# A change to a kernel

A Trainium2 kernel in Tile. Each change is traced through the code before it is run; then its result is given, and at the end why.

## The reference

~~~python
import numpy as np
def setup_inputs():
    batch, heads, seq, dim = 8, 8, 512, 64
    return {
        "q": np.random.randn(batch, heads, seq, dim).astype(np.float32),
        "k": np.random.randn(batch, heads, seq, dim).astype(np.float32),
    }
def reference(q: np.ndarray, k: np.ndarray) -> np.ndarray:
    scale = 1.0 / np.sqrt(q.shape[-1])
    return (np.einsum('bhqd,bhkd->bhqk', q, k) * scale).astype(np.float32)
import numpy as _np_drawn
_drawn = setup_inputs
def setup_inputs():
    _np_drawn.random.seed(56809997)
    return _drawn()
~~~

## The kernel

This version passes the check below.

~~~python
import concourse.bass as bass
import concourse.tile as tile
from concourse import bass_utils, mybir
def kernel_body(
    tc: tile.TileContext,
    q: bass.AP,
    k: bass.AP,
    out: bass.AP,
):
    nc = tc.nc
    B, H, S, D = q.shape
    scale = 1.0 / (D ** 0.5)
    P = 128
    Q = 32
    UNITS = B // 2
    G = H // 2
    M = P // (2 * H)
    R = S // M
    J = R // 2
    RO = 8
    U = S // RO
    JJ = J // RO
    ALL = 2 * B
    f32 = mybir.dt.float32
    bf16 = mybir.dt.bfloat16
    mult = mybir.AluOpType.mult
    names = ["ready", "zeroed", "pe", "next0", "next1", "act0", "act1", "dve0", "dve1"]
    sem = {name: nc.alloc_semaphore(name) for name in names}
    load_sems = [nc.alloc_semaphore(f"load{n}") for n in range(2 * UNITS)]
    halves = [load_sems[0], nc.alloc_semaphore("load0b")]
    store_sems = [nc.alloc_semaphore(f"store{n}") for n in range(3)]
    q_r = q.rearrange("(v b) (x s h) (m j) d -> v (s h m) (b x) (j d)", b=2, x=2, s=2, j=R)
    k_r = k.rearrange("(v b) (x s h) (m j) d -> v (s h m) (b x) (j d)", b=2, x=2, s=2, j=R)
    k_0 = k.rearrange("(v b) (x s h) (m j) d -> v b (s h m) x (j d)", b=2, x=2, s=2, m=Q)[0]
    out_r = out.rearrange("(v b) (x s h) (u i) k -> v s b (h u) x (i k)", b=2, x=2, s=2, i=RO)
    bigs = [nc.alloc_sbuf_tensor(f"big{n}", [P, 2, RO, S], f32)[:] for n in range(3)]
    xb = nc.alloc_sbuf_tensor("xb", [P, 2 * UNITS, J, D, 2], bf16)[:]
    kT = nc.alloc_sbuf_tensor("kT", [P, 2 * G, S], bf16)[:]
    qz = nc.alloc_sbuf_tensor("qz", [P, 2 * G, RO, P], bf16)[:]
    ps = nc.alloc_psum_tensor("ps", [P, RO, S], f32)[:]
    xw = xb.rearrange("p n w d e -> p n (w d e)").bitcast(f32).rearrange(
        "p n (w d) -> p n w d", d=D)
    kw = kT.bitcast(f32)
    qw = qz.bitcast(f32)
    def xf(v):
        return bigs[(0, 1, 2, 1)[v]].rearrange("p x i k -> p (x i k)").rearrange(
            "p (x s c) -> p x s c", x=2, s=2)
    def store_buffer(g):
        return bigs[(0, 2, 1)[g % 3]]
    def rows(v, x):
        return (k_r, q_r)[x][v]
    def load(v, x):
        nc.sync.dma_start(out=xf(v)[:, x].rearrange("p s c -> p (s c)"), in_=rows(v, x)
                          ).then_inc(load_sems[2 * v + x], 16)
    for s, queue in enumerate((nc.sync, nc.scalar)):
        first_load = queue.dma_start(
            out=xf(0)[:, 0, s].rearrange("p (x c) -> p x c", x=2), in_=k_0[s]
        ).then_inc(halves[s], 16)
        tc.no_tile_sem_insts.add(first_load.ins.name)
    tc.close()
    tc.compile()
    groups = [(0, 2, "dve"), (2, 3, "act"), (5, 3, "act")]
    share = {"act": 4, "dve": 2}
    for n in range(1, 2 * (UNITS - 1)):
        load(n // 2, n % 2)
    nc.sync.sem_inc(sem["next0"], 1)
    for x in range(2):
        nc.sync.wait_ge(sem["ready"], 3 + x)
        load(UNITS - 1, x)
    for g in range(ALL):
        for who in ("act", "dve"):
            nc.sync.wait_ge(sem[f"{who}{g // 2 % 2}"], share[who] * (g % 2 + 1))
        nc.sync.dma_start(out=out_r[g // 4, g // 2 % 2, g % 2],
                          in_=store_buffer(g).rearrange("p x i k -> p x (i k)")
                          ).then_inc(store_sems[g % 3], 16)
        for later in ((1, 2) if g == 0 else (g + 2,)):
            if later < ALL:
                if later < 3:
                    nc.sync.wait_ge(sem["ready"], 4 + 2 * later)
                else:
                    nc.sync.wait_ge(store_sems[later % 3], later // 3 * 16)
                nc.sync.sem_inc(sem[f"next{later // 2 % 2}"], 1)
    for n in range(3):
        nc.sync.wait_ge(store_sems[n], 16 * len(range(n, ALL, 3)))
    for v in range(UNITS):
        for x in range(2):
            if v or x:
                nc.gpsimd.wait_ge(load_sems[2 * v + x], 16)
            for s in range(2):
                if v == x == 0:
                    nc.gpsimd.wait_ge(halves[s], 16)
                src = xf(v)[:, x, s]
                dst = xb[:, 2 * v + x]
                if x == 0:
                    src = src.rearrange("p (w e d) -> p w e d", e=2, d=D)
                    dst = dst[:, s * J // 2:(s + 1) * J // 2].rearrange("p w d e -> p w e d")
                else:
                    src = src.rearrange("p (jj e i d) -> p jj e i d", e=2, i=RO, d=D)
                    dst = dst.rearrange("p (i jj) d e -> p jj e i d", i=RO)[
                        :, s * JJ // 2:(s + 1) * JJ // 2]
                cast = nc.gpsimd.tensor_copy(out=dst, in_=src)
            cast.then_inc(sem["ready"], 1)
    pe = nc.tensor
    waits, signals = {}, []
    for i, rows_, who in groups:
        waits[i] = (who, [w for _, _, w in groups[:groups.index((i, rows_, who)) + 1]].count(who))
        signals.append(i + rows_ - 1)
    per_half = {who: count // 2 for who, count in share.items()}
    takes = {(0, 3): ("next", 2), (1, 3): ("dve", 2 * share["dve"]), (1, 6): ("act", 2 * share["act"])}
    pe.wait_ge(sem["zeroed"], 2)
    with pe.Fori(0, ALL // 4):
        for t in range(4):
            two, r = divmod(t, 2)
            for x in range(2):
                before = (2 * t + x - 1) % 8
                for i in range(RO):
                    if i in waits:
                        who, count = waits[i]
                        pe.wait_ge(sem[f"{who}{before // 4}"], before % 4 * per_half[who] + count)
                    elif x == 0 and i == 1:
                        pe.wait_ge(sem[f"next{two}"], r + 1)
                    ins = pe.matmul(out=ps[:, i], lhsT=qz[:, 2 * t + x, i], rhs=kT[:, 2 * t + x],
                                    start=True, stop=True)
                    if i in signals:
                        ins.then_inc(sem["pe"], 1)
                    elif r == 1 and (x, i) in takes:
                        name, count = takes[x, i]
                        ins.then_inc(sem[f"{name}{1 - two}"], -count)
    def turn_keys(b, y):
        s = b % 2 * 2 * Q
        out = kw[2 * y * Q:2 * (y + 1) * Q, b % 2 * G:(b % 2 + 1) * G]
        if b < 2:
            out = out.rearrange("d g (m w) -> d g w m", m=Q)
        else:
            out = out.rearrange("d g (m w) -> d w m g", w=J)
        return nc.vector.transpose(
            out=out,
            in_=xw[s:s + 2 * Q, b // 2 * 2, :, y * Q:(y + 1) * Q])
    def turn_queries(b, y, h):
        s = (b % 2 * 2 + h) * Q
        d = (2 * y + h) * Q
        return nc.vector.transpose(
            out=qw[d:d + Q, b % 2 * G:(b % 2 + 1) * G, :, h * Q:(h + 1) * Q].rearrange(
                "d g i (m jj) -> d i jj m g", jj=JJ),
            in_=xw[s:s + Q, b // 2 * 2 + 1, :, y * Q:(y + 1) * Q].rearrange(
                "p (i jj) d -> p i jj d", i=RO))
    def steps(b):
        nc.vector.wait_ge(sem["ready"], b // 2 * 2 + 1)
        yield turn_keys(b, 0)
        yield turn_keys(b, 1)
        nc.vector.wait_ge(sem["ready"], b // 2 * 2 + 2)
        for y in range(2):
            for h in range(2):
                yield turn_queries(b, y, h)
    nc.vector.memset(qz, 0.0).then_inc(sem["zeroed"], 1)
    nc.vector.wait_ge(sem["zeroed"], 1)
    given = [("act1", 2 * share["act"]), ("dve1", 2 * share["dve"]), ("next1", 2)]
    for n, last in enumerate(steps(0)):
        if n < len(given):
            last.then_inc(sem[given[n][0]], given[n][1])
    last.then_inc(sem["zeroed"], 1)
    coming = iter(())
    count = 0
    for g in range(ALL):
        for x in range(2):
            for i, rows_, who in groups:
                count += 1
                engine = nc.scalar if who == "act" else nc.vector
                engine.wait_ge(sem["pe"], count)
                o, src = store_buffer(g)[:, x, i:i + rows_], ps[:, i:i + rows_]
                if who == "act":
                    freed = engine.mul(out=o, in_=src, mul=scale)
                else:
                    freed = engine.tensor_scalar(out=o, in0=src, scalar1=scale, scalar2=None,
                                                 op0=mult)
                freed.then_inc(sem[f"{who}{g // 2 % 2}"], 1)
            if x == 0 and g % 2 == 0 and g // 2 + 1 < 2 * UNITS:
                coming = steps(g // 2 + 1)
            for _ in range(2 if (g % 2, x) != (1, 1) else 0):
                next(coming, None)
_INS = ['q', 'k']
_OUTS = [((8, 8, 512, 512), 'float32')]
def kernel(**inputs):
    import numpy as _np
    import concourse.bacc as _bacc
    import concourse.tile as _tile
    from concourse import mybir as _mybir
    from concourse.bass_utils import run_bass_kernel_spmd as _run
    nc = _bacc.Bacc("TRN2", target_bir_lowering=False, num_devices=1)
    arrays, args = {}, []
    for name in _INS:
        a = _np.ascontiguousarray(inputs[name])
        if a.dtype.kind in "iu":
            a = a.astype(_np.int64)
        arrays[f"in_{name}_dram"] = a
        args.append(nc.dram_tensor(f"in_{name}_dram", a.shape, _mybir.dt.from_np(a.dtype), kind="ExternalInput").ap())
    for i, (shape, dtype) in enumerate(_OUTS):
        dt = _mybir.dt.from_np(_np.dtype(dtype))
        args.append(nc.dram_tensor(f"out_{i}_dram", shape, dt, kind="ExternalOutput").ap())
    with _tile.TileContext(nc) as tc:
        kernel_body(tc, *args)
    r = _run(nc, [arrays], core_ids=[0])
    got = tuple(r.results[0][f"out_{i}_dram"] for i in range(len(_OUTS)))
    return got[0]
~~~

## The check

Each version is built for the chip and then run in the instruction-level simulator with its race detector on. The run must end, and the outputs must be finite and agree with the reference within bounds. A version can fail by a data race, a semaphore race, a deadlock, NaN or inf, wrong values, a read of memory that it has not written, or a refusal by the build. The simulator fills memory that was never written with NaN and refuses most reads of bytes that still belong to an earlier tile. Tile gives a tile its slot at its first write; tiles of one tag take their slots in the order in which the code first writes them, while other ready work may be reordered; a deadlock over slots is found when the kernel is built.

## Change 1, to the kernel above

~~~diff
--- before.py
+++ after.py
@@ -18,23 +18,24 @@
     R = S // M
     J = R // 2
     RO = 8
-    U = S // RO
     JJ = J // RO
+    W = 4
     ALL = 2 * B
+    SETS = 2 * UNITS
+    SLOTS = UNITS - 1
     f32 = mybir.dt.float32
     bf16 = mybir.dt.bfloat16
-    mult = mybir.AluOpType.mult
-    names = ["ready", "zeroed", "pe", "next0", "next1", "act0", "act1", "dve0", "dve1"]
+    names = ["ready", "zeroed", "turned", "pe", "out", "act0", "act1", "freed0", "freed1", "set0", "set1"]
     sem = {name: nc.alloc_semaphore(name) for name in names}
     load_sems = [nc.alloc_semaphore(f"load{n}") for n in range(2 * UNITS)]
     halves = [load_sems[0], nc.alloc_semaphore("load0b")]
-    store_sems = [nc.alloc_semaphore(f"store{n}") for n in range(3)]
+    store_sems = [nc.alloc_semaphore(f"store{n}") for n in range(UNITS)]
     q_r = q.rearrange("(v b) (x s h) (m j) d -> v (s h m) (b x) (j d)", b=2, x=2, s=2, j=R)
     k_r = k.rearrange("(v b) (x s h) (m j) d -> v (s h m) (b x) (j d)", b=2, x=2, s=2, j=R)
     k_0 = k.rearrange("(v b) (x s h) (m j) d -> v b (s h m) x (j d)", b=2, x=2, s=2, m=Q)[0]
     out_r = out.rearrange("(v b) (x s h) (u i) k -> v s b (h u) x (i k)", b=2, x=2, s=2, i=RO)
-    bigs = [nc.alloc_sbuf_tensor(f"big{n}", [P, 2, RO, S], f32)[:] for n in range(3)]
-    xb = nc.alloc_sbuf_tensor("xb", [P, 2 * UNITS, J, D, 2], bf16)[:]
+    bigs = [nc.alloc_sbuf_tensor(f"big{n}", [P, 2, RO, S], f32)[:] for n in range(UNITS)]
+    xb = nc.alloc_sbuf_tensor("xb", [P, 2 * SLOTS, J, D, 2], bf16)[:]
     kT = nc.alloc_sbuf_tensor("kT", [P, 2 * G, S], bf16)[:]
     qz = nc.alloc_sbuf_tensor("qz", [P, 2 * G, RO, P], bf16)[:]
     ps = nc.alloc_psum_tensor("ps", [P, RO, S], f32)[:]
@@ -43,15 +44,9 @@
     kw = kT.bitcast(f32)
     qw = qz.bitcast(f32)
     def xf(v):
-        return bigs[(0, 1, 2, 1)[v]].rearrange("p x i k -> p (x i k)").rearrange(
-            "p (x s c) -> p x s c", x=2, s=2)
-    def store_buffer(g):
-        return bigs[(0, 2, 1)[g % 3]]
-    def rows(v, x):
-        return (k_r, q_r)[x][v]
-    def load(v, x):
-        nc.sync.dma_start(out=xf(v)[:, x].rearrange("p s c -> p (s c)"), in_=rows(v, x)
-                          ).then_inc(load_sems[2 * v + x], 16)
+        return bigs[v].rearrange("p x i k -> p (x i k)").rearrange("p (x s c) -> p x s c", x=2, s=2)
+    def slot(v, x):
+        return v % SLOTS * 2 + x
     for s, queue in enumerate((nc.sync, nc.scalar)):
         first_load = queue.dma_start(
             out=xf(0)[:, 0, s].rearrange("p (x c) -> p x c", x=2), in_=k_0[s]
@@ -59,30 +54,23 @@
         tc.no_tile_sem_insts.add(first_load.ins.name)
     tc.close()
     tc.compile()
-    groups = [(0, 2, "dve"), (2, 3, "act"), (5, 3, "act")]
-    share = {"act": 4, "dve": 2}
-    for n in range(1, 2 * (UNITS - 1)):
-        load(n // 2, n % 2)
-    nc.sync.sem_inc(sem["next0"], 1)
-    for x in range(2):
-        nc.sync.wait_ge(sem["ready"], 3 + x)
-        load(UNITS - 1, x)
+    for n in range(1, 2 * UNITS):
+        v, x = divmod(n, 2)
+        nc.sync.dma_start(out=xf(v)[:, x].rearrange("p s c -> p (s c)"), in_=(k_r, q_r)[x][v]
+                          ).then_inc(load_sems[n], 16)
     for g in range(ALL):
-        for who in ("act", "dve"):
-            nc.sync.wait_ge(sem[f"{who}{g // 2 % 2}"], share[who] * (g % 2 + 1))
+        nc.sync.wait_ge(sem["out"], g + 1)
+        if g < ALL - 1:
+            nc.sync.sem_inc(sem[f"freed{g // 2 % 2}"], 1)
         nc.sync.dma_start(out=out_r[g // 4, g // 2 % 2, g % 2],
-                          in_=store_buffer(g).rearrange("p x i k -> p x (i k)")
-                          ).then_inc(store_sems[g % 3], 16)
-        for later in ((1, 2) if g == 0 else (g + 2,)):
-            if later < ALL:
-                if later < 3:
-                    nc.sync.wait_ge(sem["ready"], 4 + 2 * later)
-                else:
-                    nc.sync.wait_ge(store_sems[later % 3], later // 3 * 16)
-                nc.sync.sem_inc(sem[f"next{later // 2 % 2}"], 1)
-    for n in range(3):
-        nc.sync.wait_ge(store_sems[n], 16 * len(range(n, ALL, 3)))
+                          in_=bigs[g % UNITS].rearrange("p x i k -> p x (i k)")
+                          ).then_inc(store_sems[g % UNITS], 16)
+    for n in range(UNITS):
+        nc.sync.wait_ge(store_sems[n], 16)
     for v in range(UNITS):
+        if v == SLOTS:
+            nc.gpsimd.wait_ge(sem["turned"], 1)
+            nc.gpsimd.sem_inc(sem["set1"], 1)
         for x in range(2):
             if v or x:
                 nc.gpsimd.wait_ge(load_sems[2 * v + x], 16)
@@ -90,7 +78,7 @@
                 if v == x == 0:
                     nc.gpsimd.wait_ge(halves[s], 16)
                 src = xf(v)[:, x, s]
-                dst = xb[:, 2 * v + x]
+                dst = xb[:, slot(v, x)]
                 if x == 0:
                     src = src.rearrange("p (w e d) -> p w e d", e=2, d=D)
                     dst = dst[:, s * J // 2:(s + 1) * J // 2].rearrange("p w d e -> p w e d")
@@ -100,32 +88,42 @@
                         :, s * JJ // 2:(s + 1) * JJ // 2]
                 cast = nc.gpsimd.tensor_copy(out=dst, in_=src)
             cast.then_inc(sem["ready"], 1)
+        nc.gpsimd.wait_ge(sem["ready"], 2 * v + 2)
+        nc.gpsimd.sem_inc(store_sems[v], 16)
     pe = nc.tensor
-    waits, signals = {}, []
-    for i, rows_, who in groups:
-        waits[i] = (who, [w for _, _, w in groups[:groups.index((i, rows_, who)) + 1]].count(who))
-        signals.append(i + rows_ - 1)
-    per_half = {who: count // 2 for who, count in share.items()}
-    takes = {(0, 3): ("next", 2), (1, 3): ("dve", 2 * share["dve"]), (1, 6): ("act", 2 * share["act"])}
-    pe.wait_ge(sem["zeroed"], 2)
+    pe.wait_ge(sem["set0"], 1)
     with pe.Fori(0, ALL // 4):
         for t in range(4):
             two, r = divmod(t, 2)
+            was = (t + 3) % 4
+            waits = {(0, 0): (f"act{was // 2}", was % 2 * 3 + 3), (0, 1): (f"store{t}", 16),
+                     (0, W): (f"freed{was // 2}", was % 2 + 1),
+                     (1, 0): (f"act{two}", 3 * r + 1), (1, W): (f"act{two}", 3 * r + 2)}
+            takes = {(1, 1): (f"store{t}", 16)}
+            if r == 0:
+                takes |= {(0, 5): (f"act{1 - two}", 6), (0, 6): (f"freed{1 - two}", 2),
+                          (1, 2): (f"set{two}", 1)}
+            else:
+                waits[1, 6] = (f"set{1 - two}", 1)
+            every = sem | {f"store{n}": store_sems[n] for n in range(UNITS)}
             for x in range(2):
-                before = (2 * t + x - 1) % 8
                 for i in range(RO):
-                    if i in waits:
-                        who, count = waits[i]
-                        pe.wait_ge(sem[f"{who}{before // 4}"], before % 4 * per_half[who] + count)
-                    elif x == 0 and i == 1:
-                        pe.wait_ge(sem[f"next{two}"], r + 1)
+                    if (x, i) in waits:
+                        name, count = waits[x, i]
+                        pe.wait_ge(every[name], count)
                     ins = pe.matmul(out=ps[:, i], lhsT=qz[:, 2 * t + x, i], rhs=kT[:, 2 * t + x],
                                     start=True, stop=True)
-                    if i in signals:
+                    if i % W == W - 1:
                         ins.then_inc(sem["pe"], 1)
-                    elif r == 1 and (x, i) in takes:
+                    elif (x, i) in takes:
                         name, count = takes[x, i]
-                        ins.then_inc(sem[f"{name}{1 - two}"], -count)
+                        ins.then_inc(every[name], -count)
+    for g in range(ALL):
+        for n in range(4):
+            x, i = n // 2, n % 2 * W
+            nc.scalar.wait_ge(sem["pe"], 4 * g + n + 1)
+            freed = nc.scalar.mul(out=bigs[g % UNITS][:, x, i:i + W], in_=ps[:, i:i + W], mul=scale)
+            freed.then_inc(sem["out" if n == 3 else f"act{g // 2 % 2}"], 1)
     def turn_keys(b, y):
         s = b % 2 * 2 * Q
         out = kw[2 * y * Q:2 * (y + 1) * Q, b % 2 * G:(b % 2 + 1) * G]
@@ -134,50 +132,33 @@
         else:
             out = out.rearrange("d g (m w) -> d w m g", w=J)
         return nc.vector.transpose(
-            out=out,
-            in_=xw[s:s + 2 * Q, b // 2 * 2, :, y * Q:(y + 1) * Q])
+            out=out, in_=xw[s:s + 2 * Q, slot(b // 2, 0), :, y * Q:(y + 1) * Q])
     def turn_queries(b, y, h):
         s = (b % 2 * 2 + h) * Q
         d = (2 * y + h) * Q
         return nc.vector.transpose(
             out=qw[d:d + Q, b % 2 * G:(b % 2 + 1) * G, :, h * Q:(h + 1) * Q].rearrange(
                 "d g i (m jj) -> d i jj m g", jj=JJ),
-            in_=xw[s:s + Q, b // 2 * 2 + 1, :, y * Q:(y + 1) * Q].rearrange(
+            in_=xw[s:s + Q, slot(b // 2, 1), :, y * Q:(y + 1) * Q].rearrange(
                 "p (i jj) d -> p i jj d", i=RO))
-    def steps(b):
-        nc.vector.wait_ge(sem["ready"], b // 2 * 2 + 1)
-        yield turn_keys(b, 0)
-        yield turn_keys(b, 1)
-        nc.vector.wait_ge(sem["ready"], b // 2 * 2 + 2)
+    nc.vector.memset(qz, 0.0).then_inc(sem["zeroed"], 1)
+    nc.vector.wait_ge(sem["zeroed"], 1)
+    for b in range(SETS):
+        if b >= 2:
+            nc.vector.wait_ge(sem["pe"], 8 * (b - 1))
+        if b % 2 == 0:
+            nc.vector.wait_ge(sem["ready"], b + 1)
+        for y in range(2):
+            last = turn_keys(b, y)
+            if b == 0:
+                last.then_inc(sem[("act1", "freed1")[y]], (6, 2)[y])
+        if b % 2 == 0:
+            nc.vector.wait_ge(sem["ready"], b + 2)
         for y in range(2):
             for h in range(2):
-                yield turn_queries(b, y, h)
-    nc.vector.memset(qz, 0.0).then_inc(sem["zeroed"], 1)
-    nc.vector.wait_ge(sem["zeroed"], 1)
-    given = [("act1", 2 * share["act"]), ("dve1", 2 * share["dve"]), ("next1", 2)]
-    for n, last in enumerate(steps(0)):
-        if n < len(given):
-            last.then_inc(sem[given[n][0]], given[n][1])
-    last.then_inc(sem["zeroed"], 1)
-    coming = iter(())
-    count = 0
-    for g in range(ALL):
-        for x in range(2):
-            for i, rows_, who in groups:
-                count += 1
-                engine = nc.scalar if who == "act" else nc.vector
-                engine.wait_ge(sem["pe"], count)
-                o, src = store_buffer(g)[:, x, i:i + rows_], ps[:, i:i + rows_]
-                if who == "act":
-                    freed = engine.mul(out=o, in_=src, mul=scale)
-                else:
-                    freed = engine.tensor_scalar(out=o, in0=src, scalar1=scale, scalar2=None,
-                                                 op0=mult)
-                freed.then_inc(sem[f"{who}{g // 2 % 2}"], 1)
-            if x == 0 and g % 2 == 0 and g // 2 + 1 < 2 * UNITS:
-                coming = steps(g // 2 + 1)
-            for _ in range(2 if (g % 2, x) != (1, 1) else 0):
-                next(coming, None)
+                last = turn_queries(b, y, h)
+        last.then_inc(sem["turned" if b == 1 else f"set{b % 2}"], 1)
+    nc.vector.sem_inc(sem["set0"], 1)
 _INS = ['q', 'k']
 _OUTS = [((8, 8, 512, 512), 'float32')]
 def kernel(**inputs):
~~~

### Trace

1. The diff, in order.
 - Constants: `U` and `mult` go; `W=4`, `SETS=8`, `SLOTS=3` come.
 - Semaphores: `next*`/`dve*` go; `turned`, `out`, `freed0/1`, `set0/1` come; there are four store semaphores.
 - SBUF: `bigs` goes from 3 to 4 and `xb` from 8 slots to 6, with `slot(v, x)`.
 - Sync: all loads are issued at once; stores are gated by `out`, and `freed*` is raised.
 - GpSimd: waits for `turned` before v=3, raises `set1`, and raises `store_sems[v]` by 16.
 - PE: a new table of waits and takes, with `pe` raised at i=3 and i=7.
 - ACT: evacuates all PSUM in four groups of four banks.
 - DVE: only memset and transposes, paced by `pe`.

2. Space. `bigs` is 4 x 2*8*512*4 = 131072 bytes per partition. `xb` is 6*32*64*2*2 = 49152, `kT` 8192, `qz` 16384. The sum is 204800 bytes, 200 KiB. The Trainium skill gives about 208 KiB usable after the DMA scratch, so 8 KiB remains.

3. Names and shapes. `out_r` names only `i=RO`, so `U` was unused; `mult` served only the removed `tensor_scalar`. `scalar.mul` takes [128, 4, 512], 2048 elements from PSUM, under the 4K free limit on the Scalar engine, in fp32. Signals sit at i=3 and i=7; takes sit at (0,5), (0,6), (1,1), (1,2). No matmul needs two increments.

4. Input buffers. Each v has its own `bigs[v]`, so loads need no wait against each other. ACT writes `bigs[0]` at g=0: are the casts finished reading it? GpSimd runs `wait_ge(sem["ready"], 2 * v + 2)` before `sem_inc(store_sems[v], 16)`, PE waits `store0 >= 16` before matmul (0,1), and ACT waits `pe >= 1`, raised by (0,3). That chain closes it, and likewise for g=1, 2, 3 with v=1, 2, 3.

5. The `xb` slots. v=3 reuses v=0's slots, read by sets b=0 and b=1. `turned` is raised by b=1's last transpose, and the Vector queue is strict FIFO, so all earlier transposes are finished too. GpSimd waits on it before v=3's casts. DVE reaches that point with only `ready >= 1` and `>= 2`, so there is no cycle.

6. kT and qz. Each g raises `pe` four times, a set eight. b=2 waits `pe >= 8`: set 0 done. b=5 waits 32: set 3 done. b=7 waits 48: set 5 done. These are exactly the previous users of the same parity. The `ready` counts are b=0: 1, 2; b=2: 3, 4; b=6: 7, 8, matching two increments per v. The zero halves of `qz` are written before `zeroed`, which DVE waits on itself; PE starts on `set0`, raised by b=0's last transpose.

7. `set0` and `set1`. `set1` gets its token for b=1 from GpSimd after `turned`, so the order from DVE to PE is carried. PE waits on it at g=1 (1,6) and takes it at g=2 (1,2). b=3 adds its own only after `pe >= 16`, past that take. `set0`: b=0's token is waited for before the loop and taken at g=0 (1,2); b=2's comes after `pe >= 8`, waited for at g=3 (1,6), taken at g=4. There are five waits, five increments counting the last `sem_inc`, and four takes.

8. Could the last `nc.vector.sem_inc(sem["set0"], 1)` satisfy the wrong wait? It follows b=7's wait `pe >= 48`, which needs g=11's (1,7) complete, past the g=11 wait on `set0`. That wait consumed b=6's increment, so b=6 is settled too. The increment may fall before or after the take at g=12 (1,2): 1 to 2 to 1, or 1 to 0 to 1. The only later wait is g=15 (1,6), after PE has waited on ACT work that follows g=12. No wait sees the ambiguity. The passing version has the same shape in `next1`, raised by Sync after g=0 while PE takes its seed at t=1.

9. PSUM banks. At g, (0,0) waits `act` for the previous g's n=2: at g=1 `act0 >= 3`, at g=2 `act0 >= 6`. (0,4) waits `freed`, raised by Sync after `out >= g`, which is n=3. (1,0) waits `3r+1` and (1,4) `3r+2`, which are n=0 and n=1 of the same g. So each group of four banks is rewritten only after its last reader, and DVE no longer touches PSUM. A conflict finds no opening.

10. Takes of `act` and `freed`. The seeds `act1 = 6` and `freed1 = 2` come from b=0's key transposes, before `set0`. g=0 waits for 6 and 2, then takes them at (0,5) and (0,6). The next `act1` increment is at g=2, which needs `pe >= 9`, after those matmuls. `freed1` next rises after `out >= 3`. At g=2 `act0` and `freed0` are taken; they next rise at g=4. At g=15, `freed1 >= 1` comes from g=14; the skipped increment for g=15 has no waiter.

11. Store semaphores mix GpSimd, PE and DMA updates. The Trainium skill wants a DMA semaphore at 0 at its first DMA use. For store0: GpSimd 16, PE takes 16 at g=0 (1,1), then Sync issues the store after `out >= 1`, which needs `pe >= 4` from (1,7). MATMULs complete in program order, so the value is 0 by then. At g=4 the wait `>= 16` can be met only by the full DMA. At the end store0 was taken at g=12, and Sync's last wait of 16 can be met only by g=12's store; the other three are alike.

12. Deadlock check. PE stalls at g=1 (1,6) until GpSimd finishes v=0 to 2; those need only loads. At g=3 (0,1) it needs v=3's casts, which need only `turned` and loads. At g=3 (1,6) it needs b=2, which needs `pe >= 8` and `ready` 4. The last trip ends on the extra token. The list runs dry with no cycle.

13. Weighing. The riskiest access is ACT rewriting `bigs[g % UNITS]` while a store or cast may still read it; PE's `(f"store{t}", 16)` wait closes it. Residual doubt lies in how the checker treats negative updates on a DMA semaphore and the unordered `set0` token. The forecast is a pass.

Verdict before the run: it passes the check (chance of passing: 83 in 100).

### Result

The version passed the check. It also gave the right result on a Trainium2 chip.

## Why change 1 passed

A near version read memory that it had not written, or went out of bounds:

~~~text
RuntimeError: Attempt to read data for sbuf tensor kT (id: 11) accessed memory that's partially uninitialized
~~~

From that version to this one:

~~~diff
--- before.py
+++ after.py
@@ -92,4 +92,5 @@
         nc.gpsimd.sem_inc(store_sems[v], 16)
     pe = nc.tensor
+    pe.wait_ge(sem["set0"], 1)
     with pe.Fori(0, ALL // 4):
         for t in range(4):
@@ -101,7 +102,8 @@
             takes = {(1, 1): (f"store{t}", 16)}
             if r == 0:
-                waits[0, 2] = (f"set{two}", 1)
                 takes |= {(0, 5): (f"act{1 - two}", 6), (0, 6): (f"freed{1 - two}", 2),
                           (1, 2): (f"set{two}", 1)}
+            else:
+                waits[1, 6] = (f"set{1 - two}", 1)
             every = sem | {f"store{n}": store_sems[n] for n in range(UNITS)}
             for x in range(2):
@@ -157,4 +159,5 @@
                 last = turn_queries(b, y, h)
         last.then_inc(sem["turned" if b == 1 else f"set{b % 2}"], 1)
+    nc.vector.sem_inc(sem["set0"], 1)
 _INS = ['q', 'k']
 _OUTS = [((8, 8, 512, 512), 'float32')]
~~~

The easiest place to break is the hand-over of `kT` and `qz` from the transposes to PE. The first matmul's own wait is `act1 >= 6`. That seed is raised by `turn_keys(0, 0)` alone, which fills only partitions 0 to 63 of `kT` for set 0. `pe.wait_ge(sem["set0"], 1)` before the loop holds PE until the last transpose of b=0; the Vector queue is FIFO and `set0` rises on completion, so keys and queries are all there.

The near version had no such wait. It placed the set wait at (0, 2), so (0, 0) and (0, 1) ran ahead of it. "kT … partially uninitialized" fits (0, 0) reading 128 partitions when only half are guaranteed; that (0, 0) is the matmul that read it is likely, as the message names `kT` but no instruction.

Later sets are covered at the end of the set before: `waits[1, 6]` at g=1, 3, 5 and so on comes before (0, 0) of the next set. The wait at g=15 has no following set, so `nc.vector.sem_inc(sem["set0"], 1)` after b=7 feeds it; without it PE would stall there (not run).

The deciding rule is from the code: the wait must stand before the set's first matmul. The kernel before the change did this with `pe.wait_ge(sem["zeroed"], 2)`.

The trace in hindsight. Steps 6 and 7 decided it: "PE starts on `set0`, raised by b=0's last transpose", and the early waits at (1,6) for later sets. The recount agrees: 204800 bytes; five `set0` waits (before the loop, g=3, 7, 11, 15), five increments, four takes (g=0, 4, 8, 12); `pe` 8 per set. Step 13 named the rewrite of `bigs` as the riskiest access; that is a sound risk and closed, but the near version broke at `kT`, which step 6 had closed. The pass settles for the checker step 13's doubts about negative updates on the store semaphores and the unordered last `set0` token; the separate chip run gave the right result. No step rested on left-out lines.

To carry over. When a change moves a data-ready wait inside a matmul loop, check that it precedes the first matmul reading the new set, the first trip included. Check also which transpose raises any seeded token that might let that matmul start early, and that a wait looking one set ahead has an increment for its last trip.
